# A change to a kernel

A Trainium2 kernel in Tile. Each change is traced through the code before it is run; then its result is given, and at the end why.

## The inputs

From the reference program:

~~~python
D_MODEL = 1024
BATCH = 1
SEQ = 256
DEPTH = 2
N_META = 16
CHUNK = 128
PAD = CHUNK
ROPE_THETA = 10000.0
EPS = 1e-6
LB_FLOOR = 1e-30
RET_HEADS = 4
RET_DK = 128
RET_DV = 256
HG_HEADS = 8
HG_DK = 128
HG_DV = 128
DA_HEADS = 8
DA_DH = 64
DA_DV = 2 * DA_DH
N_BRANCH = 3
BRANCH_WIDTH = 1024
D_FF = 2816
CONV_W = 3
Q_BLOCK = 128
MASK_VALUE = -1e30
RET_QK_W = RET_HEADS * RET_DK
RET_V_W = RET_HEADS * RET_DV
HG_K_W = HG_HEADS * HG_DK
HG_V_W = HG_HEADS * HG_DV
DA_QK_W = DA_HEADS * 2 * DA_DH
DA_V_W = DA_HEADS * DA_DV
IN_SPLITS = (RET_QK_W, RET_QK_W, RET_V_W, RET_V_W, HG_K_W, HG_K_W, HG_V_W, HG_V_W, DA_QK_W, DA_QK_W, DA_V_W, N_BRANCH * D_MODEL)
IN_WIDTH = sum(IN_SPLITS)
F32 = jnp.float32
MLA_HEADS = 4
MLA_Q_RANK = 256
MLA_KV_RANK = 128
MLA_NOPE = 64
MLA_ROPE = 32
MLA_V = 64
CONV_WIDTH = 256
CONV_K = 3
DSA_HEADS = 4
DSA_HEAD_DIM = 64
IDX_HEADS = 8
IDX_DIM = 32
DSA_TOPK_MAX = 256
GLA_HEADS = 4
GLA_DK = 32
GLA_DV = 64
GLA_GATE_RANK = 16
GLA_TAU = 16.0
def setup_inputs(seed=0):
    out = dict(first_inputs(seed))
    for name, value in second_inputs(seed + 1).items():
        if name != "x":
            out[name + "_2"] = value
    return out
def setup_inputs(seed=0):
    import zlib
    import numpy as np
    out = dict(_drawn_inputs(seed))
    spreads = {}
    factors = {'mla_q_norm_g_2': 6.956, 'mla_kv_norm_g_2': 3.991, 'gla_b_gate_2': 2.868}
    for name, (base, spread) in spreads.items():
        noise = np.random.default_rng([zlib.crc32(name.encode()), seed]).standard_normal(out[name].shape)
        drawn = base * np.exp(spread * noise) if base else spread * noise
        out[name] = __import__('jax').numpy.asarray(drawn.astype(out[name].dtype))
    for name, factor in factors.items():
        out[name] = (out[name] * factor).astype(out[name].dtype)
    return out
~~~

## The kernel

This version passes the check below. Parts that the changes do not touch are left out, as marked.

~~~python
import math
from collections import deque
from contextlib import ExitStack
import numpy as np
import concourse.bass as bass
import concourse.tile as tile
from concourse import mybir
from concourse._compat import with_exitstack
F32 = mybir.dt.float32
F32R = mybir.dt.float32r
BF16 = mybir.dt.bfloat16
U8 = mybir.dt.uint8
# ... lines 13 to 16 left out
P = 128
D = 1024
KD = D // P
SEQ = 256
NM = 16
NT = NM + SEQ
DEPTH = 2
DFF = 2816
KF = DFF // P
EPS = 1e-6
NEG = -1e30
LB_FLOOR = 1e-30
THETA = 10000.0
BR1 = (1, 2, 0)
BR2 = (1, 0, 3, 2)
HP = 0
HPS = 0
HPE = 200
RAWB = 3
AHEAD = 3
HLB = 5
LNEXP = "natural_log_exp_and_others"
IN2 = {}
_o = 0
for _n, _w in (("cq", 256), ("ckv", 128), ("krope", 32), ("cb", 256), ("cc", 256), ("cx", 256),
               ("dq", 256), ("dk", 64), ("dv", 64), ("iq", 256), ("ik", 32), ("iw", 8),
               ("gq", 128), ("gk", 128), ("gv", 256), ("glr", 16), ("gr", 256), ("gate", 4096)):
    IN2[_n] = _o
    _o += _w
LEVELS = (64, 32, 16, 8, 4, 2, 1)
def shape_constants():
    f = np.float32
    t = np.arange(NT, dtype=f)
# ... lines 50 to 55 left out
    same = (q[:, None] // NM) == (q[None, :] // NM)
# ... lines 57 to 67 left out
    cols = np.stack([inv2, sg2, even, 1.0 - even], axis=1)
    c1 = np.concatenate([ident, caus, metam, cda, sda, cre, sre, cols], axis=1).astype(f)
# ... lines 70 to 77 left out
    qq = np.arange(SEQ)
    gap = qq[None, :] - k[:, None]
    d0 = np.where(gap[:, None, :] >= 0, np.exp(lg[None, :, None] * np.maximum(gap, 0)[:, None, :]), 0.0) * sc
    dm = np.zeros((P, 2, SEQ))
# ... lines 82 to 89 left out
VECS = (("nmix", "norm_mix_g"), ("nffn", "norm_ffn_g"), ("nfin", "norm_final_g"), ("lb", "hg_lb"),
        ("sub", "da_subln_g"), ("amix", "attn_norm_g_2"), ("affn", "ffn_norm_g_2"), ("afin", "final_norm_g_2"),
# ... lines 92 to 94 left out
for _n, _w in (("nmix", 16), ("nffn", 16), ("nfin", 8), ("lb", 16), ("sub", 2), ("amix", 16), ("affn", 16),
# ... lines 96 to 101 left out
def weight_plan():
    units, chunks = {}, []
    def unit(key, kind, w, nk, cols):
        nf = sum(c[1] for c in cols)
        step = max(1, CHUNK // nf)
        for k0 in range(0, nk, step):
            n = min(step, nk - k0)
            chunks.append((n, nf, [(c[2] if len(c) > 2 else w, k0, n, c[0], c[1]) for c in cols]))
        units.setdefault(key, []).append((kind, nk, nf, -(-nk // step)))
    def feats(key, w, nk, c0, nf, first_k=False):
        c = c0
        while c < c0 + nf:
            wd = 512 if first_k and c == c0 and nf >= 512 else 256
            unit(key, "k" if wd == 512 else "f", w, nk, [(c, wd)])
            c += wd
    for li in range(DEPTH):
        w = ("w_in", li)
        o = dict(rq=0, rk=512, rv=1024, rg=2048, hq=3072, hf=4096, hi=5120, hg=6144, dq=7168, dk=8192, dv=9216, mg=10240)
        for g in range(2):
            for i, nm in enumerate(("hf", "hq", "hi", "hg")):
                feats((li, nm, g), w, KD, o[nm] + 512 * g, 512, first_k=(g == 0 and i == 0))
        for g in range(2):
            for nm in ("dk", "dq", "dv"):
                feats((li, nm, g), w, KD, o[nm] + 512 * g, 512)
        for nm in ("rk", "rq"):
            feats((li, nm, 0), w, KD, o[nm], 512)
# ... lines 128 to 136 stand in the diff
        for j in range(KF // 2):
            wf = ("w_ffn_in", li)
            if j == 0:
                unit((li, "fi", j), "k", wf, KD, [(0, 256), (DFF, 256)])
            else:
# ... lines 142 to 145 left out
    for li in range(DEPTH):
        w = ("w_in_2", li)
        o = IN2
        unit((li, "2a"), "k", w, KD, [(o["iq"], 256), (o["cq"], 256)])
        unit((li, "2misc"), "f", w, KD, [(o["krope"], 32), (o["krope"] + 16, 16), (o["krope"], 16), (o["ik"], 40), (o["glr"], 24)])
        unit((li, "2b"), "f", w, KD, [(o["ckv"], 128), (o["dk"], 128)])
# ... lines 152 to 162 left out
        for i, br in enumerate(BR2):
            for b in BR2[i + (i > 0):i + 2]:
                feats((li, "2gate", b), w, KD, o["gate"] + 1024 * b, 1024)
            for c in (0, 512):
                unit((li, "2wb", br), "f", ("w_branch_2", li, br), 2, [(c, 512)])
# ... lines 168 to 179 left out
def lay_out(x):
# ... lines 181 to 183 left out
    for i, (nk, nf, srcs) in enumerate(chunks):
# ... lines 185 to 194 left out
    xt = xt.reshape(KD, P, NT).transpose(1, 0, 2).reshape(P, -1)
    out = {"ws": ws, "xv": np.concatenate(vec + [xt], axis=1), "cvw": conv.reshape(DEPTH, -1, P).transpose(2, 0, 1)}
    return {n: np.ascontiguousarray(v) for n, v in out.items()}
class Stream:
    def __init__(self, tc, src, chunks, raw_pool, hl_pool, raw_bufs, ahead):
        self.tc, self.nc = tc, tc.nc
        self.src, self.chunks = src, chunks
        self.raw_pool, self.hl_pool = raw_pool, hl_pool
        self.raw_bufs, self.ahead = raw_bufs, ahead
        self.raws, self.parts = {}, {}
        self.small = 4
        self.n_dma = self.n_split = self.n_get = 0
    def _dma(self):
# ... lines 208 to 210 left out
        raw = self.raw_pool.tile([P, BLOCK], F32, name="wraw", tag="wraw")
        for j, (nk, nf, _) in enumerate(self.chunks[i:i + 2]):
# ... lines 213 to 220 left out
    def _split(self):
# ... lines 222 to 227 left out
        raw = self.raws.pop(i)
        h = self.hl_pool.tile([P, nk, nf], F32R, name="wh", tag="wh")
        l = self.hl_pool.tile([P, nk, nf], F32R, name="wl", tag="wl")
        self.nc.scalar.activation(h, raw, AF.Copy)
        self.nc.vector.tensor_tensor(l, raw, h.bitcast(F32), ALU.subtract)
# ... lines 233 to 236 left out
    def get(self):
# ... lines 238 to 241 left out
        return self.parts.pop(i)
class Background:
    def __init__(self):
        self.lanes = [deque(), deque(), deque()]
        self.turn = 0
        self.credit = 0.0
    def add(self, g, lane=0, key=None):
# ... lines 249 to 268 left out
    def need(self, *keys):
        def left():
            return [l for l, q in enumerate(self.lanes) if any(k in keys for k, _ in q)]
# ... lines 272 to 275 left out
def kernel_body(ctx: ExitStack, tc: tile.TileContext, a: dict):
    nc = tc.nc
    V, S, T, G = nc.vector, nc.scalar, nc.tensor, nc.gpsimd
    PSUM = bass.MemoryType.PSUM
    const = ctx.enter_context(tc.tile_pool(name="const", bufs=1))
    rawp = ctx.enter_context(tc.tile_pool(name="rawp", bufs=RAWB))
# ... lines 282 to 290 stand in the diff
        return pools["act"].tile(list(shape), dt, name=name, tag="sm", bufs=24)
    def one(name, shape, dt=F32):
        return pools["act"].tile(list(shape), dt, name=name, tag=name, bufs=1)
    def psm(name, shape):
        return ps_mx.tile(list(shape), F32, name=name, tag="mx")
    tt, ts, stt = V.tensor_tensor, V.tensor_scalar, V.scalar_tensor_tensor
    b1 = ExitStack()
    pools["act"] = b1.enter_context(tc.tile_pool(name="act1", bufs=1))
    xv = const.tile([P, NVEC + KD * NT], F32, name="xv")
    vec, XR = xv[:, 0:NVEC], xv[:, NVEC:].rearrange("p (k t) -> p k t", t=NT)
    c1 = const.tile([P, 3 * P + 4 * NT + 4], F32, name="c1")
    cvw = const.tile([P, DEPTH, 4 * 2 * KF], F32, name="cvw")
    ident = c1[:, 0:P]
    o0 = 3 * P
    cda, sda = c1[:, o0:o0 + NT], c1[:, o0 + NT:o0 + 2 * NT]
    cre, sre = c1[:, o0 + 2 * NT:o0 + 3 * NT], c1[:, o0 + 3 * NT:o0 + 4 * NT]
    ccol = c1[:, o0 + 4 * NT:]
    lmask = const.tile([P, len(LEVELS), P], U8, name="lmask")
# ... lines 309 to 319 stand in the diff
    units, chunks = weight_plan()
    st = Stream(tc, a["ws"], chunks, rawp, hlp, RAWB, AHEAD)
    bg = Background()
    def lin(key, xs, n, evac, nbg=1, each=None, mx=False):
        idx = 0
        for kind, nk, nf, nch in units[key]:
            nft = nf // P
            if kind == "k":
                pss = [ps_lin.tile([P, 512], F32, name="lin", tag="lin") for _ in range(nft)]
                k = 0
                for _ in range(nch):
                    h, l = st.get()
                    for kk in range(h.shape[1]):
                        xh, xl = xs(k)
                        for f in range(nft):
                            hf, lf = h[:, kk, f * P:(f + 1) * P], l[:, kk, f * P:(f + 1) * P]
                            T.matmul(pss[f][:, :n], hf, xh, start=(k == 0), stop=False)
                            T.matmul(pss[f][:, :n], lf, xh, start=False, stop=False)
                            T.matmul(pss[f][:, :n], hf, xl, start=False, stop=(k == nk - 1))
# ... lines 339 to 346 left out
            else:
                chs = [st.get() for _ in range(nch)]
                for f in range(nft):
                    ps = psm("linm", (P, 512)) if mx else ps_lin.tile([P, 512], F32, name="lin", tag="lin")
                    k = 0
                    for h, l in chs:
                        for kk in range(h.shape[1]):
                            xh, xl = xs(k)
                            hf, lf = h[:, kk, f * P:(f + 1) * P], l[:, kk, f * P:(f + 1) * P]
                            T.matmul(ps[:, :n], hf, xh, start=(k == 0), stop=False)
                            T.matmul(ps[:, :n], lf, xh, start=False, stop=False)
                            T.matmul(ps[:, :n], hf, xl, start=False, stop=(k == nk - 1))
# ... lines 359 to 370 left out
    def sigmoid(pairs):
        act_batch([(o, i, AF.Sigmoid) for o, i in pairs])
    def silu(o, i, last):
        if last:
# ... lines 375 to 387 stand in the diff
    def split(h, l, x):
# ... lines 389 to 436 stand in the diff
        nc.sync.dma_start(xv[:, c:e], a["xv"][:, c:e])
        c = e
        if j < 4:
            st._dma()
# ... lines 441 to 444 left out
    lmf = t4("lmf", shape=(P, len(LEVELS), P))
# ... lines 446 to 448 left out
    for i, t in enumerate((ident_b, caus_b, metam_b)):
        V.tensor_copy(t, c1[:, i * P:(i + 1) * P])
    def rope_tile(out, ps, cR, sR, half, scale, q0=0):
        sw = t1("ropesw", shape=(P, NT - q0))
        out, cR, sR = out[:, q0:], cR[:, q0:], sR[:, q0:]
        for b in range(0, P, 2 * half):
            S.activation(sw[b:b + half], ps[b + half:b + 2 * half], AF.Copy, scale=scale)
            S.activation(sw[b + half:b + 2 * half], ps[b:b + half], AF.Copy, scale=scale)
        stt(out, ps, scale, cR, ALU.mult, ALU.mult)
        tt(sw, sw, sR, ALU.mult)
        tt(out, out, sw, ALU.add)
    def v_natural(vT, name):
        res = t4(name, shape=(P, 2, 4, P))
# ... lines 462 to 467 left out
    def mixer1(li, xp):
        q0 = NM - 2 if li + 1 == DEPTH else 0
        R = xp.R
        xp.normalize()
        S.preload_act_table_set(LNEXP)
        if li:
            h0, h1 = vcol("lb", 0, 8), vcol("lb", 8, 8)
# ... lines 475 to 477 left out
            for i, h in enumerate((h0, h1)):
                tt(lbt[:, i], h, m, ALU.subtract)
# ... lines 480 to 484 left out
            ts(lbt[:, 1], lbt[:, 1], LB_FLOOR, None, ALU.max)
        BH = {b: [None, None] for b in range(3)}
        BL = {b: [None, None] for b in range(3)}
        def new_branch(b, g):
            if BH[b][g] is None:
                BH[b][g] = t4(f"bh{b}{g}", F32R)
                BL[b][g] = t4(f"bl{b}{g}", F32R)
# ... lines 492 to 495 left out
        def hgrn(g, f, k, q, vT, gt):
            hs = range(4)
            m0 = 64 * g
            qf = t4("hqf")
            tt(qf, q, f, ALU.mult)
            at0 = t4("hat0", shape=(P, 4, SEQ))
            at1 = t1("hat1", shape=(P, 4, P))
            eb, ebt, o = {1: f}, t4("heb"), 0
            for s in (2, 4, 8, 16, 32, 64, 128):
                nb = (NT if s <= NM else SEQ) // s
                eb[s] = ebt.rearrange("p h t -> p (h t)")[:, o:o + 4 * nb].rearrange("p (h b) -> p h b", h=4)
                o += 4 * nb
# ... lines 508 to 519 left out
            def update(s):
# ... lines 521 to 523 left out
                nb = (NT - o) // (2 * s)
                for x, a0, c in ((k, 0, 1), (qf, s, 0)):
                    xv = x[:, :, o:].rearrange("p h (b c) -> p h b c", c=2 * s)[:, :, :, a0:a0 + s]
                    tt(xv, xv, ev[:, :, :, c:c + 1].to_broadcast([P, 4, nb, s]), ALU.mult)
# ... lines 528 to 579 left out
            for h in hs:
                r0 = m0 + 32 * (h // 2)
# ... lines 582 to 584 left out
            for hp in range(2):
                po = psm("hpo", (P, 2, 2, P))
                r0 = m0 + 32 * hp
# ... lines 588 to 598 left out
        def head_norm(po):
            p, n, w = po.shape
            sq, ms, u, r = t1("fsq", shape=(p, w)), sm("fms", (p, n)), sm("fu", (p, n)), sm("fr", (p, n))
# ... lines 602 to 612 left out
        def finish(dh, dl, x, sg=None, gcol=None):
            if gcol is None:
                o = t1("fg", shape=tuple(x.shape))
                tt(o, x, sg, ALU.mult)
                split(dh, dl, o)
            else:
                S.activation(dh, x, AF.Identity, scale=gcol)
                stt(dl, x, gcol, dh.bitcast(F32), ALU.mult, ALU.subtract)
# ... lines 621 to 692 left out
        def da(g, q, k, vT):
# ... lines 694 to 702 left out
            n0, n1 = NM + P, NT
            W = {}
            def soft(h):
# ... lines 706 to 711 left out
                sums = sm("dsum", (P, 2, 2))
                for m in range(2):
                    r0 = 64 * m
                    ps = psm("dps", (P, n0 + n1))
                    T.matmul(ps[:, 0:n0], q[r0:r0 + 64, h, NM:NM + P], k[r0:r0 + 64, h, 0:n0], start=True, stop=False)
                    T.matmul(ps[:, NM:n0], ident_b, caus_b, start=False, stop=True)
                    T.matmul(ps[:, n0:], q[r0:r0 + 64, h, NM + P:], k[r0:r0 + 64, h, :], start=True, stop=False)
                    T.matmul(ps[:, n0 + n0:], ident_b, caus_b, start=False, stop=True)
                    for i, sl in enumerate((slice(0, n0), slice(n0, n0 + n1))):
                        V.tensor_reduce(nmx[:, m, i:i + 1], ps[:, sl], AX.X, ALU.max, negate=True)
                        S.activation(p[:, m, sl], ps[:, sl], AF.Exp, bias=nmx[:, m, i:i + 1], accum_out=sums[:, m, i:i + 1])
                V.reciprocal(sums, sums)
                ts(sums[:, 1], sums[:, 1], nlam[:, 0:1], None, ALU.mult)
                for i, sl in enumerate((slice(0, n0), slice(n0, n0 + n1))):
                    ts(w[:, j, sl], p[:, 0, sl], sums[:, 0, i:i + 1], None, ALU.mult)
                    stt(w[:, j, sl], p[:, 1, sl], sums[:, 1, i:i + 1], w[:, j, sl], ALU.mult, ALU.add)
            def flip(hp):
                w = W.pop(hp)
                r0 = 64 * g + 32 * hp
                pm = psm("dpm", (P, SEQ))
                wm = t1("dwm", shape=(P, 2, 2, NM))
                for i in range(2):
                    V.tensor_copy(wm[:, i], w[:, :, i * n0:i * n0 + NM])
                    T.matmul(pm[r0:r0 + 32, i * P:(i + 1) * P], wm[:, i].rearrange("p j t -> p (j t)"), ident,
                             start=True, stop=True)
                wtm = t1("dwtm", shape=(P, 2, SEQ))
                for j in range(2):
                    ts(wtm[r0:r0 + 32, j], pm[r0:r0 + 32], ccol[r0:r0 + 32, 2 + j:3 + j], None, ALU.mult)
# ... lines 740 to 749 left out
            def values(hp, wtm, wts):
                r0 = 64 * g + 32 * hp
                po = psm("dpo", (P, 2, 2, P))
                for j in range(2):
                    h, wt = 2 * hp + j, wts[j]
                    for i in range(2):
# ... lines 756 to 758 left out
                        T.matmul(po[:, i, j], wtm[r0:r0 + 32, j, i * P:(i + 1) * P], dvst[r0:r0 + 32], start=False, stop=True)
# ... lines 760 to 779 left out
        def da_meta():
            p = t1("dmp", shape=(P, 2, P))
            nmx, sums = sm("nmx", (P, 2)), sm("dsum", (P, 2))
            for m in range(2):
                r0 = 64 * m
                ps = psm("dps", (P, P))
                T.matmul(ps, dm["q"][r0:r0 + 64].rearrange("p h t -> p (h t)"),
                         dm["k"][r0:r0 + 64].rearrange("p h t -> p (h t)"), start=True, stop=False)
                T.matmul(ps, ident_b, metam_b, start=False, stop=True)
                V.tensor_reduce(nmx[:, m:m + 1], ps, AX.X, ALU.max, negate=True)
                S.activation(p[:, m], ps, AF.Exp, bias=nmx[:, m:m + 1], accum_out=sums[:, m:m + 1])
            V.reciprocal(sums, sums)
            ts(sums[:, 1:2], sums[:, 1:2], nlam[:, 0:1], None, ALU.mult)
            w = t1("dmw", shape=(P, P))
            ts(w, p[:, 0], sums[:, 0:1], None, ALU.mult)
            stt(w, p[:, 1], sums[:, 1:2], w, ALU.mult, ALU.add)
# ... lines 796 to 803 left out
        for g in range(2):
            q, k, vT = (t4(f"d{n}") for n in ("q", "k", "v"))
            lin((li, "dk", g), xp.xs, NT, lambda i, ps: rope_tile(k[:, i], ps, cda, sda, 32, 1.0), 2)
            if q0:
                G.memset(q[:, :, 0:q0], 0.0)
            lin((li, "dq", g), from_t(xp.xs, q0), NT - q0, lambda i, ps: rope_tile(q[:, i], ps, cda, sda, 32, 0.125, q0), 2)
# ... lines 810 to 816 stand in the diff
        lin((li, "rq", 0), from_t(xp.xs, q0), NT - q0, lambda i, ps: rope_tile(rq[:, i], ps, cre, sre, 64, 1.0, q0), 2)
        rvst = one("rvst", [64, 2, P], F32)
        rsg = one("rsg", [P, 2, 4, NM], F32)
        def ret(g, vT, gt, rcd, rcm):
            vn = v_natural(vT, "rvn")
# ... lines 822 to 830 left out
            for j in range(2):
                V.tensor_copy(kmp[:, j, NM * j:NM * j + NM], rk[:, 2 * g + j, 0:NM])
            pm = psm("rpm", (P, 2, SEQ))
            r0 = 32 * g
            for j in range(2):
                T.matmul(pm[r0:r0 + 32, j], kmp[:, j], rq[:, 2 * g + j, NM:], start=True, stop=True)
            atm = t1("ratm", shape=(P, 2, SEQ))
            tt(atm[r0:r0 + 32], pm[r0:r0 + 32], rcm[r0:r0 + 32, 0:2 * SEQ].rearrange("p (a b) -> p a b", b=SEQ), ALU.mult)
            yield
            for j in range(2):
                h = 2 * g + j
                ps = psm("rps", (P, 3 * P))
                T.matmul(ps[:, 0:SEQ], rk[:, h, NM:NM + P], rq[:, h, NM:], start=True, stop=True)
                T.matmul(ps[:, SEQ:], rk[:, h, NM + P:], rq[:, h, NM + P:], start=True, stop=True)
                at = t1("rat", shape=(P, 3 * P))
                tt(at[:, 0:SEQ], ps[:, 0:SEQ], rcd[:, h], ALU.mult)
                tt(at[:, SEQ:], ps[:, SEQ:], rcd[:, h, 0:P], ALU.mult)
                yield
                po = psm("rpo", (P, 2, 2 * P))
                for i in range(2):
                    T.matmul(po[:, i], at[:, i * P:(i + 1) * P], vn[:, 0, 2 * j:2 * j + 2], start=True, stop=False)
                    if i:
                        T.matmul(po[:, i], at[:, SEQ:], vn[:, 1, 2 * j:2 * j + 2], start=False, stop=False)
                    T.matmul(po[:, i], atm[r0:r0 + 32, j, i * P:(i + 1) * P], rvst[r0:r0 + 32], start=False, stop=True)
# ... lines 855 to 858 left out
        def ret_meta(rcm):
            ps = psm("rps", (P, 64))
            km, qm = t1("rkm", shape=(P, 4, NM)), t1("rqm", shape=(P, 4, NM))
            V.tensor_copy(km, rk[:, :, 0:NM])
            V.tensor_copy(qm, rq[:, :, 0:NM])
            T.matmul(ps[0:64], km.rearrange("p h t -> p (h t)"), qm, start=True, stop=True)
            at = t1("rat", shape=(64, 64))
            tt(at, ps[0:64], rcm[0:64, 2 * SEQ:2 * SEQ + 64], ALU.mult)
# ... lines 867 to 871 left out
            pt = psm("fpt", (P, 2, 4, NM))
            for f in range(2):
                T.transpose(pt[:, f].rearrange("p h t -> p (h t)"), o[:, 0, f * P:(f + 1) * P], ident[0:64, 0:64])
            for g in range(2):
                for f in range(2):
# ... lines 877 to 883 stand in the diff
            vT, gt = t4("rv"), t4("rg")
            run_rows((li, "rv", g), vT, 2)
            run_rows((li, "rg", g), gt, 2, t0=q0)
            act_batch([(gt, gt, AF.Silu)])
            for j in range(2):
                for hf in range(2):
                    V.tensor_copy(rsg[:, hf, 2 * g + j], gt[:, 2 * j + hf, 0:NM])
            bg.add(ret(g, vT, gt, rcd, rcm), 1, ("r", g))
# ... lines 892 to 909 stand in the diff
            if bi == 2:
                yH = [t4(f"yh{i}", F32R) for i in range(2)]
                yL = [t4(f"yl{i}", F32R) for i in range(2)]
            def ev_b(i, ps):
                sg, yt = sig[i // 4][:, i % 4, q0:], y[i // 4][:, i % 4, q0:]
                if bi == 0:
                    tt(yt, ps, sg, ALU.mult)
                else:
                    tt(sg, ps, sg, ALU.mult)
                    tt(yt, yt, sg, ALU.add)
# ... lines 920 to 926 stand in the diff
                x = XR[:, j, q0:]
                tt(x, x, ps, ALU.add)
                xp2.tile(j, x)
            lin((li, "wo", i), lambda k: (yH[k // 4][:, k % 4, q0:], yL[k // 4][:, k % 4, q0:]), NT - q0, ev_o)
        return xp2
    def ffn1(li, xp, nxt, last):
        R, n = xp.R, xp.n
        xp.normalize()
        hH = [t4(f"fh{i}", F32R) for i in range(6)]
        hL = [t4(f"fl{i}", F32R) for i in range(6)]
        def conv(ps, ft, first):
            u = ps
            c = t1("cc", shape=(P, n))
            if first:
                u = t1("cu", shape=(P, n))
                tt(u, ps, R, ALU.mult)
            w = cvw[:, li]
            S.activation(c, u, AF.Identity, scale=w[:, 88 + ft:89 + ft], bias=w[:, 132 + ft:133 + ft])
            stt(c[:, 1:], u[:, :n - 1], w[:, 44 + ft:45 + ft], c[:, 1:], ALU.mult, ALU.add)
            stt(c[:, 2:], u[:, :n - 2], w[:, ft:ft + 1], c[:, 2:], ALU.mult, ALU.add)
# ... lines 947 to 961 left out
        t0 = n - SEQ if last else 0
        for i in range(2):
            def ev_o(f, ps):
                j = 4 * i + f
                x = XR[:, j, NM if last else 0:]
# ... lines 967 to 1001 stand in the diff
        pi = t1("pos_i", I32, (P, SEQ))
        psrc = a["positions_2"]
        nc.sync.dma_start(pi, bass.AP(tensor=psrc.tensor, offset=psrc.offset, ap=[[0, P], [1, SEQ]]))
        ang, n, r = (t1(f"pos_{x}", shape=(P, SEQ)) for x in "anr")
        V.tensor_copy(ang, pi)
        ts(ang, ang, ccol[:, 0:1], None, ALU.mult)
        big = 1.5 * 2.0 ** 23
        ts(n, ang, 1.0 / (2 * math.pi), big, ALU.mult, ALU.add)
        ts(n, n, -big, None, ALU.add)
# ... lines 1011 to 1013 left out
        stt(r, n, -c_1, ang, ALU.mult, ALU.add)
        stt(r, n, -c_2, r, ALU.mult, ALU.add)
        stt(r, n, -c_3, r, ALU.mult, ALU.add)
        lim = 3.1415925
        ts(r, r, lim, -lim, ALU.min, ALU.max)
        S.activation(n, r, AF.Sin)
        ts(sin2, n, ccol[:, 1:2], None, ALU.mult)
        stt(r, r, -1.0, r, ALU.mult, ALU.max)
        V.memset(hpi, math.pi / 2)
        S.activation(cos2, r, AF.Sin, scale=-1.0, bias=hpi)
    hpi = const.tile([P, 1], F32, name="hpi")
# ... lines 1025 to 1035 left out
    for li in range(DEPTH):
        nc.sync.dma_start(gup[104:120, li], a["gla_w_gate_up_2"][li])
    N2 = SEQ
# ... lines 1039 to 1042 left out
    def mixer2(li, xp):
        R = xp.R
# ... lines 1045 to 1048 left out
        def rows(dst, scale=1.0):
            def ev(i, ps):
                S.activation(dst[:, i], ps, AF.Copy, scale=scale)
            return ev
        def attention(b, scores, m0, m1, vn):
            for hp in range(2):
                po = psm("apo", (P, N2))
                for j in range(2):
                    h = 2 * hp + j
                    ps = psm("aps", (P, 3 * P))
                    for sl, qs, ks, mk, msl in ((slice(0, P), slice(0, P), slice(0, P), m0, slice(0, P)),
                                                (slice(P, 3 * P), slice(P, N2), slice(0, N2), m1,
                                                 slice(3 * P - m1.shape[-1], 3 * P))):
                        for x, (qt, kt) in enumerate(scores(h)):
                            T.matmul(ps[:, sl], qt[:, qs], kt[:, ks], start=(x == 0), stop=False)
                        T.matmul(ps[:, msl], ident_b, mk, start=False, stop=True)
                    p = t1("ap", shape=(P, 3 * P))
                    nmx, sums = sm("anmx", (P, 2)), sm("asum", (P, 2))
                    for i, sl in enumerate((slice(0, P), slice(P, 3 * P))):
                        V.tensor_reduce(nmx[:, i:i + 1], ps[:, sl], AX.X, ALU.max, negate=True)
                        S.activation(p[:, sl], ps[:, sl], AF.Exp, bias=nmx[:, i:i + 1], accum_out=sums[:, i:i + 1])
                    V.reciprocal(sums, sums)
                    for i, sl in enumerate((slice(0, P), slice(P, 3 * P))):
                        ts(p[:, sl], p[:, sl], sums[:, i:i + 1], None, ALU.mult)
# ... lines 1073 to 1084 left out
        iq, cq = w2("iq"), w2("cq")
        ikr, krr, glw = (t1(n, shape=(P, N2)) for n in ("ikr", "krr", "glw"))
        tab = t1("rtab", shape=(P, 2, N2))
        tt(tab[0:64, 0], cos2[0:64], R[0:64], ALU.mult)
        tt(tab[0:64, 1], sin2[0:64], R[0:64], ALU.mult)
        def ev_a(i, ps):
            tt((iq if i < 2 else cq)[:, i % 2], ps, R, ALU.mult)
        lin((li, "2a"), xp.raw, N2, ev_a)
        xp.norm(1)
        def ev_misc(i, ps):
# ... lines 1095 to 1099 left out
            for q in range(4):
                tt(ikr[32 * q:32 * q + 32], ps[64:96], R[64:96], ALU.mult)
            tt(glw[96:128], ps[96:128], R[96:128], ALU.mult)
# ... lines 1103 to 1106 left out
        def indexer():
# ... lines 1108 to 1111 left out
            ts(iw, pi[:, :, 0:8], 1.0 / 16, None, ALU.mult)
            s0, s1 = t1("is0", shape=(P, P)), t1("is1", shape=(P, N2))
            yield
            for h in range(8):
                r0 = 32 * (h % 4)
                ps = psm("ips", (P, 3 * P))
                qt, kt = iq[r0:r0 + 32, h // 4], ikr[r0:r0 + 32]
# ... lines 1119 to 1122 left out
                for i, (dst, sl) in enumerate(((s0, slice(0, P)), (s1, slice(P, 3 * P)))):
                    if h == 0:
                        ts(dst, rl[:, sl], iw[:, i, h:h + 1], None, ALU.mult)
                    else:
                        stt(dst, rl[:, sl], iw[:, i, h:h + 1], dst, ALU.mult, ALU.add)
# ... lines 1128 to 1130 left out
            for x, dst, n in ((s0, sel0, P), (s1, sel1, N2)):
# ... lines 1132 to 1139 left out
                ts(x, x, low, NEG, ALU.not_equal, ALU.mult)
# ... lines 1141 to 1143 left out
        ckv = t1("ckv", shape=(P, N2))
# ... lines 1145 to 1147 left out
        def ev_b(i, ps):
            if i == 0:
                tt(ckv, ps, R, ALU.mult)
            else:
                for q in range(2):
                    tt(dkr[64 * q:64 * q + 64], ps[0:64], R[0:64], ALU.mult)
                tt(dvT[64:128], ps[64:128], R[64:128], ALU.mult)
        lin((li, "2b"), xp.raw, N2, ev_b, each=lambda: xp.norm(1), mx=True)
        bg.add(indexer(), 0, 'ix')
# ... lines 1157 to 1174 stand in the diff
            S.activation(qh[:, j], cq[:, j], AF.Identity, scale=gc)
            stt(ql[:, j], cq[:, j], gc, qh[:, j].bitcast(F32), ALU.mult, ALU.subtract)
        gc = vcol("mkv", li)
        S.activation(kh[:, 0], ckv, AF.Identity, scale=gc)
        stt(kl[:, 0], ckv, gc, kh[:, 0].bitcast(F32), ALU.mult, ALU.subtract)
        tq = t1("mtq", shape=(P, 2, N2))
# ... lines 1181 to 1186 stand in the diff
        lin((li, "2gqk"), xp.xs, N2, ev_g)
        gv, gr = w2("gv"), w2("gr")
        lin((li, "2gv"), xp.xs, N2, rows(gv))
        lin((li, "2gr"), xp.xs, N2, rows(gr))
        sg = w2("gsig")
        sigmoid([(sg, gr)])
        tt(gr, gr, sg, ALU.mult)
        def gla():
# ... lines 1195 to 1197 left out
            ts(z, pz, vcol("gb", li), None, ALU.add)
            stt(e, z, -1.0, z, ALU.mult, ALU.min)
            S.activation(e, e, AF.Exp)
            S.activation(e, e, AF.Ln, bias=1.0)
            stt(z, z, 0.0, e, ALU.min, ALU.subtract)
# ... lines 1203 to 1210 left out
            ts(sb[:, 0:N2], z, 1.0 / 16, None, ALU.mult)
            S.activation(eb[:, 0:N2], sb[:, 0:N2], AF.Exp)
            o, nb = 0, N2
            while nb > 2:
                sv = sb[:, o:o + nb].rearrange("p (b c) -> p b c", c=2)
                tt(sb[:, o + nb:o + nb + nb // 2], sv[:, :, 0], sv[:, :, 1], ALU.add)
                o, nb = o + nb, nb // 2
            S.activation(eb[:, N2:o + nb], sb[:, N2:o + nb], AF.Exp)
# ... lines 1219 to 1224 left out
            for s in (1, 2, 4, 8, 16, 32, 64):
# ... lines 1226 to 1242 left out
                nb = N2 // s
                ev = eb[:, o:o + nb].rearrange("p (b c) -> p b c", c=2)
                o += nb
                for x, a0, c in ((gk, 0, 1), (qf, s, 0)):
                    xv = x.rearrange("p (b c) -> p b c", c=2 * s)[:, :, a0:a0 + s]
                    tt(xv, xv, ev[:, :, c:c + 1].to_broadcast([P, nb // 2, s]), ALU.mult)
# ... lines 1249 to 1255 left out
            for hp in range(2):
# ... lines 1257 to 1268 left out
                ms = psm("gms", (P, N2))
                T.matmul(ms, bo64, s_, start=True, stop=True)
                r = rsqrt(ms, (P, N2), "gr")
                stt(o, o, vcol("gn", li), r, ALU.mult, ALU.mult)
# ... lines 1273 to 1276 left out
        def ev_q(i, ps):
            if i < 2:
                stt(qn[:, i], ps, msc, Rq, ALU.mult, ALU.mult)
# ... lines 1280 to 1316 left out
        def ev_cb(i, ps):
            y = t1("cy", shape=(P, N2))
            wc = [vcol("cw", 6 * li + 2 * j + i) for j in range(3)]
            u = cx[:, i]
            ts(y, u, wc[2], None, ALU.mult)
            stt(y[:, 1:], u[:, :N2 - 1], wc[1], y[:, 1:], ALU.mult, ALU.add)
            stt(y[:, 2:], u[:, :N2 - 2], wc[0], y[:, 2:], ALU.mult, ALU.add)
# ... lines 1324 to 1327 left out
        gates = {}
        def gate(b):
            sig = gates[b] = [w2("mg") for _ in range(4)]
            def ev_gate(i, ps):
                S.activation(half(sig, i), ps, AF.Copy)
                if i == KD - 1:
                    sigmoid([(t, t) for t in sig])
            lin((li, "2gate", b), xp.xs, N2, ev_gate, 2)
        for bi, b in enumerate(BR2):
            for nb in BR2[bi + (bi > 0):bi + 2]:
                gate(nb)
            sig = gates.pop(b)
            if bi == 0:
                y = [w2("y") for _ in range(4)]
            bg.need(b)
            if bi == 3:
                yH = [w2("yh", F32R) for _ in range(4)]
                yL = [w2("yl", F32R) for _ in range(4)]
            def ev_br(i, ps):
                sg, yt = half(sig, i), half(y, i)
                if bi == 0:
                    tt(yt, ps, sg, ALU.mult)
                else:
                    tt(sg, ps, sg, ALU.mult)
                    tt(yt, yt, sg, ALU.add)
# ... lines 1353 to 1359 stand in the diff
                tt(X(j), X(j), ps, ALU.add)
                xp2.tile(j, X(j))
            lin((li, "2wo", i), lambda k: (half(yH, k), half(yL, k)), N2, ev_o)
        return xp2
    gat = con2.tile([P, 4, 3, P], F32, name="gat")
# ... lines 1365 to 1369 left out
    class Output:
        def __init__(self):
            self.acc = t1("nacc", shape=(P, N2))
            self.pt = {}
            self.po = [[psm(f"po{i}{j}", (P, 4, P)) for j in range(2)] for i in range(2)]
        def tile(self, j, x):
            if j == 0:
                S.activation(self.acc, x, AF.Square)
            else:
                sq = t1("xsq", shape=(P, N2))
                S.activation(sq, x, AF.Square)
                tt(self.acc, self.acc, sq, ALU.add)
            xg = t1("xg", shape=(P, N2))
            S.activation(xg, x, AF.Identity, scale=vcol("afin", j))
            for i in range(2):
                T.transpose(self.po[i][j // 4][:, j % 4], xg[:, i * P:(i + 1) * P], ident)
# ... lines 1386 to 1392 stand in the diff
                    v = t1("ot")
                    if j:
                        S.activation(v, self.po[i][j], AF.Identity, scale=r[:, i:i + 1])
                    else:
                        ts(v, self.po[i][j].rearrange("p a c -> p (a c)"), r[:, i:i + 1], None, ALU.mult)
                    nc.sync.dma_start(a["out"][0, i * P:(i + 1) * P, 512 * j:512 * j + 512], v)
    def ffn2(li, xp, nxt):
        R = xp.R
# ... lines 1401 to 1403 left out
        for j in range(KF // 2):
            gs = {}
            def ev(i, ps):
                if i < 2:
                    g = t1("fg", shape=(P, N2))
                    if j < 2:
                        tt(g, ps, R, ALU.mult)
                    silu(g, g if j < 2 else ps, 2 * j + i == KF - 1)
                    gs[i] = g
                else:
# ... lines 1414 to 1416 left out
                    if j < 2:
                        tt(u, u, R, ALU.mult)
# ... lines 1419 to 1421 left out
        for i in range(2):
            def ev_o(f, ps):
                j = 4 * i + f
                tt(X(j), X(j), ps, ALU.add)
                nxt.tile(j, X(j))
            lin((li, "2fo", i), lambda k: (half(hH, k), half(hL, k)), N2, ev_o)
# ... lines 1428 to 1434 stand in the diff
    import concourse.bacc as bacc
    from concourse.bass_utils import run_bass_kernel_spmd
    nc = bacc.Bacc("TRN2", target_bir_lowering=False, num_devices=1)
    arrays, args = {}, {}
    inputs = {n: np.asarray(v) for n, v in inputs.items()}
# ... lines 1440 to 1446 left out
    args["out"] = nc.dram_tensor("out_0_dram", (1, SEQ, D), F32, kind="ExternalOutput").ap()
# ... lines 1448 to 1451 left out
~~~

## The check

Each version is built for the chip and then run in the instruction-level simulator with its race detector on. The run must end, and the outputs must be finite and agree with the reference within bounds. A version can fail by a data race, a semaphore race, a deadlock, NaN or inf, wrong values, a read of memory that it has not written, or a refusal by the build. The simulator fills memory that was never written with NaN and refuses most reads of bytes that still belong to an earlier tile. Tile gives a tile its slot at its first write; tiles of one tag take their slots in the order in which the code first writes them, while other ready work may be reordered; a deadlock over slots is found when the kernel is built.

## Change 1, to the kernel above

~~~diff
--- before.py
+++ after.py
@@ -128,9 +128,8 @@
         for g in range(2):
             for nm in ("rv", "rg"):
                 feats((li, nm, g), w, KD, o[nm] + 512 * g, 512)
-        for i, br in enumerate(BR1):
-            for b in BR1[i + (i > 0):i + 2]:
-                feats((li, "mg", b), w, KD, o["mg"] + 1024 * b, 1024)
+        for br in BR1:
+            feats((li, "mg", br), w, KD, o["mg"] + 1024 * br, 1024)
             feats((li, "wb", br), ("w_branch", li, br), KD, 0, 1024)
         for i in range(2):
             unit((li, "wo", i), "k", ("w_out", li), KD, [(512 * i, 512)])
@@ -282,9 +281,11 @@
     hlp = ctx.enter_context(tc.tile_pool(name="hlp", bufs=HLB))
     ps_lin = ctx.enter_context(tc.tile_pool(name="ps_lin", bufs=4, space=PSUM))
     ps_mx = ctx.enter_context(tc.tile_pool(name="ps_mx", bufs=4, space=PSUM))
-    pools = {"n4": 23, "n1": 7}
+    pools = {"n4": 20, "n1": 7}
     def t4(name, dt=F32, shape=(P, 4, NT)):
         return pools["act"].tile(list(shape), dt, name=name, tag="t4", bufs=pools["n4"])
+    def x4(name, dt=F32, shape=(P, 4, NT)):
+        return const.tile(list(shape), dt, name=name, tag="x4", bufs=4)
     def t1(name, dt=F32, shape=(P, 512)):
         return pools["act"].tile(list(shape), dt, name=name, tag="t1", bufs=pools["n1"])
     def sm(name, shape, dt=F32):
@@ -309,11 +310,11 @@
     ident_b = const.tile([P, P], BF16, name="ident_b")
     caus_b = const.tile([P, P], BF16, name="caus_b")
     metam_b = const.tile([P, P], BF16, name="metam_b")
-    ones = const.tile([P, 3, P], F32, name="ones")
-    for i, v in enumerate((D, P, 256)):
-        V.memset(ones[:, i], 1.0 / v)
-    eps = const.tile([P, 1], F32, name="eps")
-    V.memset(eps, EPS)
+    ones = const.tile([P, P], F32, name="ones")
+    V.memset(ones, 1.0 / D)
+    eps = const.tile([P, 2], F32, name="eps")
+    V.memset(eps[:, 0:1], EPS)
+    V.memset(eps[:, 1:2], EPS * EPS)
     def vcol(name, i, w=1):
         c = VCOL[name] + i
         return vec[:, c:c + w]
@@ -375,13 +376,13 @@
             act_batch([(o, i, AF.Silu)])
         else:
             S.activation(o, i, AF.Silu)
-    def rsqrt(ms, shape, name, pool=t1):
+    def rsqrt(ms, shape, name, pool=t1, add=EPS):
         u = pool(name + "u", shape=shape)
         r0 = pool(name + "r0", shape=shape)
         r = pool(name + "r", shape=shape)
-        S.activation(u, ms, AF.Ln, bias=eps[:shape[0]])
+        S.activation(u, ms, AF.Ln, bias=eps[:shape[0], 0:1] if add == EPS else eps[:shape[0], 1:2])
         S.activation(r0, u, AF.Exp, scale=-0.5)
-        stt(u, ms, EPS, r0, ALU.add, ALU.mult)
+        stt(u, ms, add, r0, ALU.add, ALU.mult)
         stt(u, u, -0.5, r0, ALU.mult, ALU.mult)
         stt(r, u, 1.5, r0, ALU.add, ALU.mult)
         return r
@@ -389,48 +390,76 @@
         S.activation(h, x, AF.Copy)
         tt(l, x, h.bitcast(F32), ALU.subtract)
     class XPrep:
-        def __init__(self, gname, gi, n):
-            self.g, self.gi, self.n = gname, gi, n
+        def __init__(self, cols, n):
+            self.g, self.n = cols, n
             self.per = 4 if n > SEQ else 2
-            mk = t4 if n > SEQ else t1
-            self.h = [mk(f"xh{i}", F32R, (P, self.per, n)) for i in range(KD // self.per)]
-            self.l = [mk(f"xl{i}", F32R, (P, self.per, n)) for i in range(KD // self.per)]
-            self.h2 = self.l2 = None
             self.acc = t1("xacc", shape=(P, n))
+            self.h = [x4(f"xh{i}", F32R) for i in range(2)]
+            self.l = [x4(f"xl{i}", F32R) for i in range(2)]
             self.x = []
             self.R = None
+            self.done = 0
+        def square(self, acc, j, x, **kw):
+            if j == 0:
+                S.activation(acc, x, AF.Square, **kw)
+            else:
+                sq = t1("xsq", shape=(P, self.n))
+                S.activation(sq, x, AF.Square, **kw)
+                tt(acc, acc, sq, ALU.add)
         def tile(self, j, x):
             self.x.append(x)
-            gc = vcol(self.g, self.gi * KD + j)
             h, l = self.raw(j)
-            S.activation(h, x, AF.Identity, scale=gc)
-            stt(l, x, gc, h.bitcast(F32), ALU.mult, ALU.subtract)
-            if j == 0:
-                S.activation(self.acc, x, AF.Square)
-            else:
-                sq = t1("xsq", shape=(P, self.n))
-                S.activation(sq, x, AF.Square)
-                tt(self.acc, self.acc, sq, ALU.add)
+            S.activation(h, x, AF.Identity, scale=self.g[j])
+            stt(l, x, self.g[j], h.bitcast(F32), ALU.mult, ALU.subtract)
+            self.sums(j, x)
+        def mean(self, acc):
+            ms = psm("xms", (P, self.n))
+            T.matmul(ms, ones, acc, start=True, stop=True)
+            return ms
+        def sums(self, j, x):
+            self.square(self.acc, j, x)
             if j == KD - 1:
-                ms = psm("xms", (P, self.n))
-                T.matmul(ms, ones[:, 0], self.acc, start=True, stop=True)
-                self.R = rsqrt(ms, (P, self.n), "xr", t1)
+                self.R = rsqrt(self.mean(self.acc), (P, self.n), "xr", t1)
         def normalize(self):
             mk = t4 if self.n > SEQ else t1
             self.h2 = [mk(f"xn{i}", F32R, (P, self.per, self.n)) for i in range(KD // self.per)]
             self.l2 = [mk(f"xm{i}", F32R, (P, self.per, self.n)) for i in range(KD // self.per)]
-            self.done = 0
         def norm(self, n):
             for j in range(self.done, min(KD, self.done + n)):
                 u = t1("xnu", shape=(P, self.n))
-                stt(u, self.x[j], vcol(self.g, self.gi * KD + j), self.R, ALU.mult, ALU.mult)
+                stt(u, self.x[j], self.g[j], self.R, ALU.mult, ALU.mult)
                 split(*self.xs(j), u)
                 self.done += 1
         def raw(self, k):
-            return self.h[k // self.per][:, k % self.per], self.l[k // self.per][:, k % self.per]
+            return self.h[k // 4][:, k % 4, 0:self.n], self.l[k // 4][:, k % 4, 0:self.n]
         def xs(self, k):
             return self.h2[k // self.per][:, k % self.per], self.l2[k // self.per][:, k % self.per]
-    xp = XPrep("nmix", 0, NT)
+    class XPrep2(XPrep):
+        def __init__(self, g1, g2, n):
+            both = const.tile([P, KD], F32, name="gboth")
+            for j in range(KD):
+                tt(both[:, j:j + 1], g1[j], g2[j], ALU.mult)
+            super().__init__([both[:, j:j + 1] for j in range(KD)], n)
+            self.g1 = g1
+            self.acc2 = t1("xacc2", shape=(P, n))
+            self.means = [const.tile([P, n], F32, name=f"xmean{i}") for i in range(2)]
+        def sums(self, j, x):
+            self.square(self.acc, j, x)
+            self.square(self.acc2, j, x, scale=self.g1[j])
+            if j == KD - 1:
+                m1, m2 = self.means
+                ts(m1, self.mean(self.acc), 1.0, None, ALU.mult)
+                stt(m2, m1, EPS, self.mean(self.acc2), ALU.mult, ALU.add)
+        def finish(self):
+            m1, m2 = self.means
+            self.R = rsqrt(m2, (P, self.n), "xr", t1, EPS * EPS)
+        def scale_x(self):
+            r = rsqrt(self.means[0], (P, self.n), "xr", t1)
+            for x, g in zip(self.x, self.g1):
+                stt(x, x, g, r, ALU.mult, ALU.mult)
+    def gains(name, li):
+        return [vcol(name, li * KD + j) for j in range(KD)]
+    xp = XPrep(gains("nmix", 0), NT)
     c = 0
     for j in range(0, KD, 2):
         e = NVEC + (j + 2) * NT
@@ -810,7 +839,7 @@
             run_rows((li, "dv", g), vT, 2)
             bg.add(da(g, q, k, vT), 1, ("d", g))
         bg.add(da_meta(), 1, "dm")
-        rq, rk = t4("rq"), t4("rk")
+        rq, rk = x4("rq"), x4("rk")
         lin((li, "rk", 0), xp.xs, NT, lambda i, ps: rope_tile(rk[:, i], ps, cre, sre, 64, 1.0), 2)
         if q0:
             G.memset(rq[:, :, 0:q0], 0.0)
@@ -877,7 +906,7 @@
                     dh, dl = (x[0][g].rearrange("p (h f) t -> p h f t", f=2)[:, :, f, 0:NM] for x in (BH, BL))
                     finish(dh, dl, pt[:, f, 2 * g:2 * g + 2], rsg[:, f, 2 * g:2 * g + 2])
             yield
-        rcd, rcm = t4("rcd", shape=(P, 4, SEQ)), t4("rcm", shape=(P, 2 * SEQ + 64))
+        rcd, rcm = x4("rcd", shape=(P, 4, SEQ)), x4("rcm", shape=(P, 2 * SEQ + 64))
         nc.sync.dma_start(rcd, a["rc"][:, 0:4 * SEQ].rearrange("p (h q) -> p h q", q=SEQ))
         nc.sync.dma_start(rcm, a["rc"][:, 4 * SEQ:])
         for g in range(2):
@@ -892,18 +921,13 @@
         bg.add(ret_meta(rcm), 1, "rm")
         y = [None, None]
         yH, yL = [None, None], [None, None]
-        gates = {}
-        def gate(b):
-            sig = gates[b] = [t4("mg0"), t4("mg1")]
+        for bi, b in enumerate(BR1):
+            sig = [t4("mg0"), t4("mg1")]
             def ev_g(i, ps):
                 S.activation(sig[i // 4][:, i % 4, q0:], ps, AF.Copy)
                 if i == KD - 1:
                     sigmoid([(t[:, :, q0:], t[:, :, q0:]) for t in sig])
             lin((li, "mg", b), from_t(xp.xs, q0), NT - q0, ev_g, 3)
-        for bi, b in enumerate(BR1):
-            for nb in BR1[bi + (bi > 0):bi + 2]:
-                gate(nb)
-            sig = gates.pop(b)
             if bi == 0:
                 y = [t4("y0"), t4("y1")]
             bg.need(*{1: ("hm",), 2: ("dm",), 0: ("rm",)}[b])
@@ -920,7 +944,7 @@
                 if bi == 2:
                     split(yH[i // 4][:, i % 4, q0:], yL[i // 4][:, i % 4, q0:], yt)
             lin((li, "wb", b), lambda k: (BH[b][k // 4][:, k % 4, q0:], BL[b][k // 4][:, k % 4, q0:]), NT - q0, ev_b, 3)
-        xp2 = XPrep("nffn", li, NT - q0)
+        xp2 = XPrep(gains("nffn", li), NT - q0)
         for i in range(2):
             def ev_o(f, ps):
                 j = 4 * i + f
@@ -967,35 +991,18 @@
                 tt(x, x, ps, ALU.add)
                 nxt.tile(j, x)
             lin((li, "fo", i), lambda k: (hH[k // 4][:, k % 4, t0:n], hL[k // 4][:, k % 4, t0:n]), n - t0, ev_o)
-    class FinalNorm:
-        def __init__(self, n):
-            self.n = n
-            self.acc = const.tile([P, n], F32, name="nacc")
-        def tile(self, j, x):
-            if j == 0:
-                S.activation(self.acc, x, AF.Square)
-            else:
-                sq = t1("xsq", shape=(P, self.n))
-                S.activation(sq, x, AF.Square)
-                tt(self.acc, self.acc, sq, ALU.add)
     for li in range(DEPTH):
         xp2 = mixer1(li, xp)
         last = li + 1 == DEPTH
-        xp = FinalNorm(SEQ) if last else XPrep("nmix", li + 1, NT)
+        xp = XPrep2(gains("nfin", 0), gains("amix", 0), SEQ) if last else XPrep(gains("nmix", li + 1), NT)
         ffn1(li, xp2, xp, last)
     b1.close()
-    pools["n1"] = 46
+    pools["n1"] = 37
     con2 = ctx.enter_context(tc.tile_pool(name="con2", bufs=1))
     pools["act"] = ctx.enter_context(tc.tile_pool(name="act2", bufs=1))
     def X(j):
         return XR[:, j, NM:]
-    ms = psm("xms", (P, SEQ))
-    T.matmul(ms, ones[:, 0], xp.acc, start=True, stop=True)
-    R = rsqrt(ms, (P, SEQ), "xr")
-    xp = XPrep("amix", 0, SEQ)
-    for j in range(KD):
-        stt(X(j), X(j), vcol("nfin", j), R, ALU.mult, ALU.mult)
-        xp.tile(j, X(j))
+    xp.finish()
     cos2 = const.tile([P, SEQ], F32, name="cos2")
     sin2 = const.tile([P, SEQ], F32, name="sin2")
     def rotary_tables():
@@ -1157,18 +1164,18 @@
         qh, ql = w2("mqh", F32R), w2("mql", F32R)
         kh, kl = w2("mkh", F32R, 1), w2("mkl", F32R, 1)
         sq = t1("msq", shape=(P, 2, N2))
-        tt(sq, cq, cq, ALU.mult)
+        stt(sq, cq, D / 256, cq, ALU.mult, ALU.mult)
         sk = t1("msk", shape=(P, N2))
-        tt(sk, ckv, ckv, ALU.mult)
+        stt(sk, ckv, D / P, ckv, ALU.mult, ALU.mult)
         dq = w2("dq")
         lin((li, "2dq"), xp.raw, N2, lambda i, ps: stt(dq[:, i], ps, 0.125, R, ALU.mult, ALU.mult),
             each=lambda: xp.norm(2), mx=True)
         ms = psm("mms", (P, N2))
         for j in range(2):
-            T.matmul(ms, ones[:, 2], sq[:, j], start=(j == 0), stop=(j == 1))
+            T.matmul(ms, ones, sq[:, j], start=(j == 0), stop=(j == 1))
         Rq = rsqrt(ms, (P, N2), "mq")
         ms = psm("mms", (P, N2))
-        T.matmul(ms, ones[:, 1], sk, start=True, stop=True)
+        T.matmul(ms, ones, sk, start=True, stop=True)
         Rk = rsqrt(ms, (P, N2), "mk")
         for j in range(2):
             gc = vcol("mq", 2 * li + j)
@@ -1181,6 +1188,8 @@
         msc = 96.0 ** -0.5
         stt(tq[:, 0], cos2, msc, Rq, ALU.mult, ALU.mult)
         stt(tq[:, 1], sin2, msc, Rq, ALU.mult, ALU.mult)
+        if li == 0:
+            xp.scale_x()
         gq, gk = (t1(n, shape=(P, N2)) for n in ("gq", "gk"))
         def ev_g(i, ps):
             S.activation((gq, gk)[i], ps, AF.Copy, scale=(32.0 ** -0.5, 1.0)[i])
@@ -1353,7 +1362,7 @@
                 if bi == 3:
                     split(half(yH, i), half(yL, i), yt)
             lin((li, "2wb", b), lambda k: (CH[b][:, k], CL[b][:, k]), N2, ev_br, 2)
-        xp2 = XPrep("affn", li, N2)
+        xp2 = XPrep(gains("affn", li), N2)
         for i in range(2):
             def ev_o(f, ps):
                 j = 4 * i + f
@@ -1386,7 +1395,7 @@
         def finish(self):
             ms = ps_lin.tile([P, 512], F32, name="oms", tag="lin")
             for i in range(2):
-                T.matmul(ms[:, i:i + 1], self.acc[:, i * P:(i + 1) * P], ones[:, 0, 0:1], start=True, stop=True)
+                T.matmul(ms[:, i:i + 1], self.acc[:, i * P:(i + 1) * P], ones[:, 0:1], start=True, stop=True)
             r = rsqrt(ms[:, 0:2], (P, 2), "or", lambda n, shape: sm(n, shape))
             for i in range(2):
                 for j in range(2):
@@ -1428,7 +1437,7 @@
     for li in range(DEPTH):
         xp2 = mixer2(li, xp)
         last = li + 1 == DEPTH
-        xp = Output() if last else XPrep("amix", li + 1, N2)
+        xp = Output() if last else XPrep(gains("amix", li + 1), N2)
         ffn2(li, xp2, xp)
     xp.finish()
 def kernel(**inputs):
~~~

### Trace

1. The hunks, in order.
- `weight_plan`: units for `mg` are laid out per branch, each just before its `wb`.
- Pools: `n4` goes from 23 to 20; a new tag `x4` in `const` has 4 slots of [P,4,272] fp32.
- `ones` shrinks to [P,P] holding 1/D; `eps` becomes [P,2] holding EPS and EPS².
- `rsqrt` gains `add`.
- `XPrep` takes a list of gain columns, and its raw `h`/`l` go to `x4`; `done` starts in the constructor. `XPrep2` adds `gboth`, `xmean0` and `xmean1`.
- `rq`, `rk`, `rcd` and `rcm` move from `t4` to `x4`.
- `gate` look-ahead is removed in `mixer1`.
- `FinalNorm` is removed; `n1` goes from 46 to 37; `xp.finish()` replaces the norm loop.
- `sq` and `sk` are scaled, and `xp.scale_x()` is added in `mixer2`.

2. Does the weight stream still match its consumer? The plan now emits mg1, wb1, mg2, wb2, mg0, wb0 for `BR1 = (1, 2, 0)`. The kernel loop runs `lin((li, "mg", b), ...)`, then `lin((li, "wb", b), ...)`, for b = 1, 2, 0. `st.get()` therefore hands out chunks in plan order, as needed. Layer 2 keeps its look-ahead on both sides.

3. Do four `x4` slots deadlock? First writes in code order:
- xp raw: h0 and l0 at j=0, h1 and l1 at j=4. All four slots are taken.
- rk (evacuation of `rk`), rq (memset or evacuation), rcd and rcm (DMA). These need the raw tiles released. The printed late layer-1 linears take `xp.xs`; the early ones are not printed, but `normalize` at the top of `mixer1` supplies `xs`, and no printed use of raw follows `rk`.
- xp2 raw, written in the `wo` evacuation. It needs rq, rk, rcd and rcm done. Their readers are `ret` for g=0 and 1 and `ret_meta`, all queued on lane 1; `bg.need("rm")` at bi=2 comes before `wo`, and "rm" was added after both "r" entries on that lane.
- nxt raw, written in `fo`, after every `fi` reader of xp2 raw.

The pattern repeats for li=1. In part two, raw is read by 2a, 2misc, 2b and 2dq, long before `2wo` writes xp2. No later first write precedes the reads that free its slot.

4. Shapes in `x4`. `raw` returns `self.h[k // 4][:, k % 4, 0:self.n]`, with n = 272, 258 or 256, each row inside 272. `rcm` is 576 elements and `rcd` 1024, both within 1088. F32 and F32R have the same size.

5. Does `t4` at 20 starve? Every tile moved out was a `t4` tile: four raw tiles early, then rq, rk, rcd and rcm. With those counted, the old remainder was 19 early and 19 from `rcd` on; it is now 20. At the first write of `y`, the worst printed case is xn/xm 4, BH/BL 12, sig 2 and y 2, exactly 20. The old case had four sigs, 22 of 23. At bi=2, xn/xm may still count until mg0 ends: 4 + BH0 4 + y 2 + sig 2 = 12, and the four yh/yl make 16. The open window lies between the last raw read and the `rk` write, where 23 slots were usable and now 20 are. Occupancy there depends on `hgrn` and `da` tiles in lines left out, so no excess can be shown.

6. `t1` in part two: eight raw [P,2,256] tiles left the tag and nine slots were removed. Against the old peak with raw live, that is 37 against 38, and the layer-2 gates still hold 8. `scale_x` adds u, r0 and r, all short-lived. The full live set is partly in lines left out. In part one, with 7 slots, XPrep2 holds acc and acc2 while xsq rotates through the remaining five; both end at j=7.

7. Space. Part one: +17408 (x4) − 13056 (three t4) + 2048 (means) + 32 − 1024 (ones) − 1024 (nacc) + 4, about +4.4 KB before padding. Part two: 17408 + 2048 + 36 − 2048 − 18432, about −1 KB. `CHUNK`, `BLOCK` and several tiles are left out, so the total cannot be formed.

8. Is the fused double norm right? With y = x·g1·r1 and r1 = (m1+e)^-½, the second factor is r1/√(r1²·ma + e) = 1/√(ma + e·m1 + e²). `stt(m2, m1, EPS, self.mean(self.acc2), ...)` gives e·m1 + ma, and `finish` adds `EPS * EPS` in both the Ln bias and the Newton step. `acc2` squares x·g1 through the activation scale. Gains g1·g2 sit in `gboth`, so raw·R equals the old value.

9. Operands. `stt(m2, ...)` has one PSUM input and one SBUF input; the Trainium skill's PSUM page allows VectorE at most one tensor input from PSUM. `ts(m1, ...)` also reads one. Each `mean` is a closed group with start and stop in its own psm tile. The `scale=self.g[j]` columns are [P,1].

10. When is X scaled? The residual must become y before `2wo` adds to it, but `norm` must read the unscaled `self.x[j]`. `scale_x` stands right before the `2gqk` linear, which reads `xp.xs(k)` for all eight k and has no `each`, so all eight norms are issued earlier. `self.x` holds `XR[:, j, NM:]`, the same bytes as `X(j)`. Tile orders the write after norm's reads. The guard `li == 0` limits it to the XPrep2 object.

11. Lifetimes across `b1.close()`: the means and `gboth` are in `const`, as are the raw tiles, and acc and acc2 are last read by `mean` in `ffn1`. `finish` makes R in act2 before `mixer2` reads `xp.R`. Both means are written at j=7 before `finish` reads them.

12. Constants: 4·cq²/1024 gives the mean over 256, and 8·ckv²/1024 the mean over 128. `ones[:, 0:1]` in Output is [P,1]. Whether `head_norm` names `eps` or `ones` is in lines left out.

13. Weighing: values, stream order, operand rules and x4 turnover hold. The riskiest new access is `scale_x` overwriting X, closed by `lin((li, "2gqk"), xp.xs, N2, ev_g)`, which requires every norm to be issued first. What remains is slot starvation in the tighter `t4`/`t1` tags, then space in part one; neither is shown by printed lines. The forecast is a pass.

Verdict before the run: it passes the check (chance of passing: 72 in 100).

### Result

The version passed the check.

## Why change 1 passed

A near version deadlocked:

~~~text
DeadlockException: Deadlock detected!
Tile y0_4741 (needed by I-4778, InstTensorTensor from kernel.py::947) is waiting for a slot of tag 't4' of pool 'act1' (bufs=20); all of that tag's slots are held by bh00_3889, bh01_4211, bh10_1577, bh11_2409, bh20_2650, bh21_3220, bl00_3890, bl01_4212, bl10_1578, bl11_2410, bl20_2651, bl21_3221, mg0_4091, mg0_4488, mg1_4092, mg1_4489, xm0_166, xm1_167, xn0_164, xn1_165.
Tile lin_4877 (needed by I-4878, InstMatmult from kernel.py::359) is waiting for a slot of tag 'lin' (without tag= or offset=, a tile's tag is its name) of pool 'ps_lin' (bufs=4); all of that tag's slots are held by lin_4753, lin_4779, lin_4815, lin_4841.
[cut]
~~~

From that version to this one (the hunks that bear on the fault; 7 others are left out):

~~~diff
--- before.py
+++ after.py
@@ -129,7 +129,6 @@
             for nm in ("rv", "rg"):
                 feats((li, nm, g), w, KD, o[nm] + 512 * g, 512)
-        for i, br in enumerate(BR1):
-            for b in BR1[i + (i > 0):i + 2]:
-                feats((li, "mg", b), w, KD, o["mg"] + 1024 * b, 1024)
+        for br in BR1:
+            feats((li, "mg", br), w, KD, o["mg"] + 1024 * br, 1024)
             feats((li, "wb", br), ("w_branch", li, br), KD, 0, 1024)
         for i in range(2):
@@ -924,7 +922,6 @@
         y = [None, None]
         yH, yL = [None, None], [None, None]
-        gates = {}
-        def gate(b):
-            sig = gates[b] = [t4("mg0"), t4("mg1")]
+        for bi, b in enumerate(BR1):
+            sig = [t4("mg0"), t4("mg1")]
             def ev_g(i, ps):
                 S.activation(sig[i // 4][:, i % 4, q0:], ps, AF.Copy)
@@ -932,8 +929,4 @@
                     sigmoid([(t[:, :, q0:], t[:, :, q0:]) for t in sig])
             lin((li, "mg", b), from_t(xp.xs, q0), NT - q0, ev_g, 3)
-        for bi, b in enumerate(BR1):
-            for nb in BR1[bi + (bi > 0):bi + 2]:
-                gate(nb)
-            sig = gates.pop(b)
             if bi == 0:
                 y = [t4("y0"), t4("y1")]
~~~

The version holds because slots of tag `t4` just suffice at the first write of `y`, with `pools["n4"]` cut from 23 to 20. At bi=0, xn/xm hold 4 and `BH`/`BL` hold 12. One gate pair, `sig = [t4("mg0"), t4("mg1")]`, makes 18, and `y = [t4("y0"), t4("y1")]` makes 20.

The near version has the same 20 slots but still runs `gate(nb)` one branch ahead. Its message lists 12 bh/bl, 4 xn/xm and two gate pairs (`mg0_4091`, `mg0_4488`, `mg1_4092`, `mg1_4489`): 20 held, none left for `y0_4741`. No holder can free first. The first pair is read together with the write of `y`; the branch 1 tiles wait for the rest of this linear, whose matmuls need a `lin` slot; the second pair, bh/bl of branches 0 and 2, and xn/xm (needed by the gate of branch 0) have readers later in the code, in or behind linears that take `lin` slots after this one. The `lin` wait is part of the same circle, since the blocked evacuation keeps PSUM slots that the remaining matmuls need.

Dropping the look-ahead, with `feats((li, "mg", br), ...)` reordered to match, removes one pair. The kernel before the change kept the look-ahead under 23 slots, where these tiles come to 22. The deciding rule, that a first write waits for a free slot of its tag, comes from the message; the count comes from the code.

On a chip. No chip run of this version is shown, and a pass in the simulator leaves that open.

The trace in hindsight. Step 5 decided it: its count at the first write of `y`, "exactly 20", matches the near version's holders once one gate pair is removed and `y0`, `y1` are added. Recounted, the figures in steps 4, 5, 7 and 8 stand. Step 2 correctly matched the stream order to the new loop.

Step 6 rested on `w2` and other lines left out, step 7 on padding and unprinted tiles, and step 10 inferred from the readers that all eight norms are issued. The pass settles the open doubts about `hgrn`/`da` occupancy, the `t1` tag and the part-one space for this checker.

To carry over. When a pool tag loses slots, count every live tile of that tag at the first write that follows a look-ahead, including operands whose last reader comes later in the code, and check that the look-ahead depth was cut to fit.
